# A change to a kernel

A Trainium2 kernel in Tile. Each change is traced through the code before it is run; then its result is given, and at the end why.

## The inputs

From the reference program:

~~~python
D_MODEL = 1024
BATCH = 1
SEQ = 256
DEPTH = 1
N_BRANCH = 4
BRANCH_WIDTH = 512
RWKV_HEADS = 8
RWKV_HEAD_DIM = BRANCH_WIDTH // RWKV_HEADS
RWKV_DECAY_RANK = 64
RWKV_ICL_RANK = 64
RWKV_VALUE_RANK = 32
RWKV_GATE_RANK = 128
RWKV_LNX_EPS = 64e-5
HGRN_HEADS = 4
HGRN_HEAD_DIM = BRANCH_WIDTH // HGRN_HEADS
MLSTM_HEADS = 4
MLSTM_HEAD_DIM = BRANCH_WIDTH // MLSTM_HEADS
CHUNK = 64
LRU_BLOCKS = 8
LRU_BLOCK_DIM = BRANCH_WIDTH // LRU_BLOCKS
LRU_C = 8.0
CONV_WIDTH = 4
N_EXPERTS = 32
TOP_K = 4
D_EXPERT = 1024
SWIGLU_LIMIT = 7.0
SWIGLU_ALPHA = 1.702
EXPERT_BLOCK = 128
D_PLE = 256
LN_EPS = 1e-5
NORM_EPS = 1e-6
DEEPNORM_ALPHA = (2 * DEPTH) ** 0.25
DEEPNORM_BETA = (8 * DEPTH) ** -0.25
RWKV_SPLITS = (BRANCH_WIDTH, BRANCH_WIDTH, BRANCH_WIDTH, RWKV_DECAY_RANK, RWKV_ICL_RANK, RWKV_GATE_RANK)
RWKV_COLS = 3 * BRANCH_WIDTH + RWKV_DECAY_RANK + RWKV_ICL_RANK + RWKV_GATE_RANK
HGRN_COLS = 4 * BRANCH_WIDTH
MLSTM_COLS = 4 * BRANCH_WIDTH + 2 * MLSTM_HEADS
~~~

The reference program's inputs, by name, type and shape:

~~~text
x: float32 [1, 256, 1024]
p: float32 [1, 1, 256, 256]
w_in_first: float32 [1024, 11016]
w_in_rest: float32 [0, 1024, 11048]
rwkv_mu: float32 [1, 1792]
rwkv_w0: float32 [1, 512]
rwkv_w2: float32 [1, 64, 512]
rwkv_a0: float32 [1, 512]
rwkv_a2: float32 [1, 64, 512]
rwkv_v0: float32 [0, 512]
rwkv_v2: float32 [0, 32, 512]
rwkv_g2: float32 [1, 128, 512]
rwkv_k_k: float32 [1, 512]
rwkv_k_a: float32 [1, 512]
rwkv_r_k: float32 [1, 8, 64]
rwkv_lnx_g: float32 [1, 512]
rwkv_lnx_b: float32 [1, 512]
hgrn_lower_bounds: float32 [1, 512]
hgrn_norm_w: float32 [1, 512]
mlstm_conv_w: float32 [1, 4, 1024]
mlstm_conv_b: float32 [1, 1024]
mlstm_i_bias: float32 [1, 4]
mlstm_f_bias: float32 [1, 4]
mlstm_norm_w: float32 [1, 512]
lru_conv_w: float32 [1, 4, 512]
lru_conv_b: float32 [1, 512]
lru_wx: float32 [1, 8, 64, 64]
lru_bx: float32 [1, 8, 64]
lru_wa: float32 [1, 8, 64, 64]
lru_ba: float32 [1, 8, 64]
lru_lambda: float32 [1, 512]
w_branch: float32 [1, 4, 512, 1024]
w_out: float32 [1, 1024, 1024]
ln1_g: float32 [1, 1024]
ln1_b: float32 [1, 1024]
router_w: float32 [1, 1024, 32]
router_b: float32 [1, 32]
expert_w_gu: float32 [1, 32, 1024, 2048]
expert_b_gu: float32 [1, 32, 2048]
expert_w_down: float32 [1, 32, 1024, 1024]
expert_b_down: float32 [1, 32, 1024]
ple_gate_w: float32 [1, 1024, 1024]
ple_proj_w: float32 [1, 256, 1024]
ln2_g: float32 [1, 1024]
ln2_b: float32 [1, 1024]
~~~

## The kernel

This version passes the check below. Parts that the changes do not touch are left out, as marked.

~~~python
import math
from contextlib import ExitStack
import numpy as np
import concourse.bass as bass
import concourse.tile as tile
from concourse import mybir
from concourse._compat import with_exitstack
F32 = mybir.dt.float32
F32R = mybir.dt.float32r
I32 = mybir.dt.int32
U32 = mybir.dt.uint32
AF = mybir.ActivationFunctionType
ALU = mybir.AluOpType
AX = mybir.AxisListType
PSUM = bass.MemoryType.PSUM
D = 1024
T = 256
# ... lines 18 to 34 left out
    out += cols("hf", H0 + 512) + cols("hq", H0) + rows("hi", H0 + 1024) + rows("hg", H0 + 1536)
    out += [("mif0", [(M0 + 2048, 4), (None, 28), (M0 + 2052, 4)], (0, KT))]
    out += cols("mq", M0) + cols("mk", M0 + 512) + rows("mv", M0 + 1024) + rows("mo", M0 + 1536)
    out += cols("lx", L0) + cols("lg", L0 + 512)
    for n in range(4):
        out += cols("g%d" % n, G0 + n * D, D)
    return out
BLOCKS = _blocks()
BLK = {}
_o = 0
for _n, _c, _k in BLOCKS:
    BLK[_n] = (_o, sum(c for _, c in _c), _k[1] - _k[0])
    _o += BLK[_n][1] * BLK[_n][2]
WTOT = _o
PCN = [("mu", 14), ("w0", 4), ("a0", 4), ("kk", 4), ("ka", 4), ("rk", 4), ("hlb", 4), ("mcw", 32), ("mcb", 8),
       ("lcw", 16), ("lcb", 4), ("lbx", 4), ("lba", 4), ("lam", 4), ("ib", 1), ("fb", 1), ("l1g", 8), ("l1b", 8), ("rb", 1), ("hnw", 4), ("mnw", 4),
       ("lnxg", 4), ("lnxb", 4)]
PC = {}
_o = 0
for _n, _c in PCN:
    PC[_n] = _o
    _o += _c
NPC = _o
RW = {}
_o = 0
for _n, _c in [("ln2g", 1024), ("ln2b", 1024)]:
    RW[_n] = (_o, _c)
    _o += _c
# ... lines 63 to 74 stand in the diff
    p = np.arange(128)
    def put(name, v):
# ... lines 77 to 86 stand in the diff
    half = (p // 32) % 2
    put("eye32", np.arange(32)[None, :, None] == half[:, None, None] + 2 * np.arange(16)[None, None, :])
    sel = np.zeros((128, 4, 128))
    for h in range(4):
        sel[h, h] = -1.0
    put("sel", sel)
    put("sel3", p[:, None] % 32 == np.arange(32)[None, :])
    put("tri", p[:, None] <= p[None, :])
    lv = np.zeros((128, len(LEVELS), 64), np.int32)
    s, t = p[:, None] % 64, np.arange(64)[None, :]
# ... lines 97 to 103 stand in the diff
        self.t, self.n = t, cols // self.G
        self.used = np.zeros(self.n, bool)
        self.freed = np.zeros(self.n, np.int64)
        self.now, self.live, self.peak, self.tight, self.low = 1, {}, 0, False, False
    def get(self, shape, dt=F32):
        n = int(np.prod(shape[1:]))
        g = -(-n // self.G)
        if g > self.n:
            return None
        w = np.lib.stride_tricks.sliding_window_view(np.where(self.used, 1 << 60, self.freed), g).max(axis=1)
        if not self.tight:
            edge = np.flatnonzero(np.diff(np.concatenate([[True], self.used, [True]]).astype(int)))
            for a, b in edge.reshape(-1, 2):
                w[a:max(a, b - g + 1)] = [(b - a - g if v < self.now - AGE else v + (1 << 30)) for v in w[a:max(a, b - g + 1)]]
        if self.tight:
            B = self.B
            if g >= B:
                w = np.where(np.arange(len(w)) % B, 1 << 60, w)
            else:
                whole = np.repeat(~self.used[:self.n // B * B].reshape(-1, B).any(axis=1), B)
                whole = np.append(whole, np.zeros(self.n - len(whole), bool))
                w = w + np.where(np.lib.stride_tricks.sliding_window_view(whole, g).any(axis=1), 1 << 40, 0)
        if self.low:
            w = np.where(w < 1 << 60, w >> 40 << 40, w) + np.arange(len(w))
        o = int(np.argmin(w))
        if w[o] >= 1 << 60:
            return None
        self.used[o:o + g] = True
# ... lines 132 to 140 left out
    def blocks(self):
        return int((~self.used[:self.n // self.B * self.B].reshape(-1, self.B).any(axis=1)).sum())
# ... lines 143 to 167 left out
def hybrid_kernel(ctx: ExitStack, tc: tile.TileContext, xT, x, w_in, pc_d, rows_d, cn_d, lv_d, wa2, g2, lrub, w_br,
                  w_out, rw_d, w_gu, b_gu, w_dn, b_dn, pT, w_pg, w_pp, out, dbg=None):
    nc = tc.nc
    V, G, S, PE, SY = nc.vector, nc.gpsimd, nc.scalar, nc.tensor, nc.sync
# ... lines 172 to 174 left out
    more = []
    late, clock = [], [0]
    def al(shape, dt=F32):
        while True:
            for a in [ar] + [a for a, _ in more]:
                ap = a.get(shape, dt)
                if ap is not None:
                    return ap
            if not late:
                break
            release(late.pop(0)[1])
        t = sl.get(F32)
        more.append((Arena(t, 2048), t))
        return more[-1][0].get(shape, dt)
# ... lines 189 to 197 left out
    def fr(*aps):
        for ap in aps:
            release(ap)
    def fr_later(*aps):
        late.extend((clock[0] + LAG, ap) for ap in aps)
# ... lines 203 to 211 left out
    def bank():
        assert banks, "no bank"
        i = banks.pop(0)
        t = psp.tile([128, 512], F32, name="bank%d" % i, tag="bank%d" % i)
        bank_of[id(t)] = i, t
        return t
    def done_with(*ts):
        for t in ts:
            banks.append(bank_of.pop(id(t))[0])
    def flat(a):
        n = len(a.shape) - 1
        return a if n == 1 else a.rearrange({2: "p a b -> p (a b)", 3: "p a b c -> p (a b c)",
                                             4: "p a b c d -> p (a b c d)"}[n])
    def fetch(src, shape, dt=F32):
        t = al(shape, dt)
        SY.dma_start(flat(t) if len(src.shape) == 2 else t, src)
        return t
    def in_slot(t, shape):
        n = int(np.prod(shape[1:]))
# ... lines 231 to 241 left out
    def pump():
        while st["next"] < len(stream):
# ... lines 244 to 284 left out
            else:
                SY.dma_start(flat(ready[key]) if len(src.shape) == 2 else ready[key], src)
# ... lines 287 to 293 left out
    def split(src, lo_eng=None):
        n = int(np.prod(src.shape[1:]))
# ... lines 296 to 299 left out
        S.copy(hi, src)
# ... lines 301 to 303 left out
        PE.matmul(o, a[0], b[0], start=first, stop=False)
        PE.matmul(o, a[0], b[1], start=False, stop=False)
        PE.matmul(o, a[1], b[0], start=False, stop=last)
# ... lines 307 to 312 left out
    def z_unit(key, off, m, last, use, name, half=None, mate=None):
        v = {}
        def pre():
            wt = ready[key]
            if key == "xw0":
# ... lines 318 to 320 left out
                for k in range(0, KT, n):
                    kk = slice(k, k + n)
                    if not last:
                        S.copy(xh[:, kk], xin[:, kk])
                        V.tensor_sub(xl[:, kk], xin[:, kk], xh[:, kk])
                    S.copy(hi[:, kk], wt[:, kk, off:off + m])
# ... lines 327 to 356 left out
    def z_tok(name, use):
        v = {}
        for i in range(2):
            key = name + str(i)
            want_block(key)
            for k0 in (0, 2):
# ... lines 363 to 366 left out
                def mm(i=i, k0=k0, key=key):
# ... lines 368 to 370 left out
                    for k in range(2):
                        kk = 4 * i + k0 + k
                        for t in range(2):
                            tt = slice(t * 128, t * 128 + 128)
# ... lines 375 to 383 left out
    def C(name):
        o, n = CN[name]
        return lz["cn"][:, o:o + n] if o < KEPT else lz["cn2"][:, o - KEPT:o - KEPT + n]
# ... lines 387 to 390 left out
    def col3(a, w):
        return a.rearrange("p (c o) -> p c o", o=1).to_broadcast([128, a.shape[1], w])
# ... lines 393 to 407 left out
    def to_channels(n, ytok, gain, more=None):
        y = new_y(n)
        for c2 in range(2):
            p = [bank(), bank()]
            for c in range(2):
                for t in range(2):
                    o = (2 * c2 + c) * 128
                    PE.transpose(p[c][:, t * 128:t * 128 + 128], ytok[t][:, o:o + 128], C("ident"))
            if more is not None:
                yield from more(c2, p, y)
                continue
            for c in range(2):
                i = 2 * c2 + c
                S.activation(y[1][:, i], p[c][:, :T], AF.Copy, scale=P(gain, i))
# ... lines 422 to 427 left out
        if dbg is not None and name in dbg:
            for t in range(2):
                SY.dma_start(dbg[name][t * 128:t * 128 + 128], ys[t])
    def rsqrt(a):
        G.tensor_tensor(a, a, lz["half"].to_broadcast(list(a.shape)), op=ALU.pow)
    def head_norm(y, eps, width, mean):
# ... lines 434 to 436 left out
        if mean:
            V.tensor_reduce(sm[:, 0], yv, axis=AX.X, op=ALU.add)
            V.tensor_scalar_mul(sm[:, 0], sm[:, 0], 1.0 / width)
            V.tensor_sub(yv, yv, hb(sm[:, 0], width))
        y2 = al([128, 512])
        S.activation(y2, y, AF.Square)
        yield
        va = sm[:, 1]
        V.tensor_reduce(va, hv(y2, width), axis=AX.X, op=ALU.add)
        V.tensor_scalar(va, va, 1.0 / width, eps, op0=ALU.mult, op1=ALU.add)
        rsqrt(va)
        yield
        V.tensor_mul(yv, yv, hb(va, width))
        fr(sm, y2)
        yield
    Z = {}
    def dest(name):
        if name not in Z:
            Z[name] = b4()
        return Z[name]
    def shifted(z, i, o):
        m = P("mu", i)
        S.activation(o, z, AF.Copy, scale=Z["omu"][:, i:i + 1])
        V.scalar_tensor_tensor(o[:, 1:], z[:, :T - 1], m, o[:, 1:], op0=ALU.mult, op1=ALU.add)
    def use_xw(c, z):
        if c == 0:
            Z["omu"] = al([128, 14])
            V.tensor_scalar(Z["omu"], pcs("mu", 14), -1.0, 1.0, op0=ALU.mult, op1=ALU.add)
        Z["xw" + str(c)] = al([128, T])
        shifted(z, 12 + c, Z["xw" + str(c)])
    z_units("xw", 2, use_xw)
# ... lines 468 to 473 stand in the diff
        G.memset(smask[:, :, 0:1], 0.0)
        yield from until("xw1")
        xwa, xg = Z["xw0"], Z["xw1"]
        S.activation(xwa[:64], xwa[:64], AF.Tanh)
        S.activation(xg, xg, AF.Sigmoid)
        yield
        sw, av = b4(), b4()
        for c2 in range(2):
            p = [bank(), bank()]
            for c in (0, 1):
                cc = slice((2 * c2 + c) * 128, (2 * c2 + c) * 128 + 128)
                for q in range(2):
                    PE.matmul(p[q][:, c * T:c * T + T], lz["wa2"][64 * q:64 * q + 64, cc], xwa[64 * q:64 * q + 64],
                              start=True, stop=True)
            for q, (o, b0) in enumerate(((sw, "w0"), (av, "a0"))):
                for c in (0, 1):
                    S.activation(o[:, 2 * c2 + c], p[q][:, c * T:c * T + T], AF.Sigmoid, bias=P(b0, 2 * c2 + c))
            done_with(*p)
            yield
        fr(xwa, lz["wa2"])
        Lp, Lx = b4(), b4()
        for c in range(4):
            V.tensor_tensor_scan(Lp[:, c], flat(smask), sw[:, c], 0.0, op0=ALU.mult, op1=ALU.add)
        yield
        G.tensor_sub(Lx, Lp, sw)
        fr(sw, smask)
        ka1 = al([128, 4])
        G.tensor_scalar(ka1, pcs("ka", 4), -1.0, 1.0, op0=ALU.mult, op1=ALU.add)
        eL, eLx, emL = b4(), b4(), b4()
        S.activation(eL, Lp, AF.Exp, scale=-KAPPA)
        yield
        S.activation(emL, Lp, AF.Exp, scale=KAPPA)
        S.activation(eLx, Lx, AF.Exp, scale=-KAPPA)
        fr(Lp, Lx)
        yield from until("k3")
        zk = Z["k"]
        kk, sq, rn = b4(), b4(), b4()
        V.tensor_mul(kk, zk, PB("kk"))
        kp = b4()
        for c in range(4):
            S.activation(kp[:, c], av[:, c], AF.Identity, scale=P("ka", c), bias=ka1[:, c:c + 1])
        fr(ka1)
        yield
        G.tensor_mul(kp, kp, zk)
        S.activation(sq, kk, AF.Square)
        yield
# ... lines 520 to 526 stand in the diff
        yield
        BK_t = sl.get(F32)
        BK = in_slot(BK_t, [128, 4, 512]).rearrange("p c (n i s) -> p c n i s", n=4, i=2)
        AR_t = sl.get(F32)
        AR = in_slot(AR_t, [128, 4, 512]).rearrange("p c (n i s) -> p c n i s", n=4, i=2)
        def ch(t):
            return t.rearrange("p c (n s) -> p (c n) s", s=64)
        def pick(t, i):
            return t.rearrange("p c n i s -> p (c n) i s")[:, :, i, :]
        V.tensor_scalar_max(rn, rn, 1e-12)
        G.tensor_mul(pick(BK, 1), ch(kp), ch(emL))
        for c in range(8):
            q = slice(c % 2 * 128, c % 2 * 128 + 128)
            V.reciprocal(rn[:, c // 2, q], rn[:, c // 2, q])
            yield
        V.tensor_mul(kk, kk, rn)
        fr(rn)
        yield
        yield from until("r3")
        zr = Z["r"]
        V.tensor_mul(av, av, kk)
        G.tensor_mul(pick(AR, 1), ch(zr), ch(eL))
        V.tensor_mul(pick(BK, 0), ch(av), ch(emL))
        yield
        V.tensor_mul(pick(AR, 0), ch(kk), ch(eLx))
        eLc = al([128, 4, 4])
        G.tensor_copy(eLc, eL.rearrange("p c (n s) -> p c n s", s=64)[:, :, :, 63])
        fr(av, kk, zk, emL, eLx, eL)
        yield
        MA, MR = [[al([128, 2, 4, 64]) for c in range(4)] for i in range(2)]
        rmask = C("rmask").rearrange("p (o s) -> p o s", o=1).to_broadcast([128, 4, 128])
        hn = [m.rearrange("p h n s -> p (h n) s") for m in MA]
        nbd = dram.tile([2, 32, 32, 32], F32, name="nbd")
        G.tensor_mul(zr, zr, PB("rk"))
        G.tensor_mul(zr, zr, kp)
# ... lines 562 to 565 left out
                             hn[c][32 * d:32 * d + 32, :, 32 * d:32 * d + 32])
        for c in range(4):
            p = [bank(), bank()]
            for n in range(4):
                for j in range(2):
                    q = slice(64 * j, 64 * j + 64)
                    PE.matmul(p[j][:, n * 128:n * 128 + 128], flat(BK[q, c, n]), flat(AR[q, c, n]), start=True,
                              stop=True)
            for j in range(2):
                pj = p[j].rearrange("p (n s) -> p n s", n=4)
                for i, m in enumerate((MA, MR)):
                    s = slice(64 * i, 64 * i + 64)
                    V.tensor_mul(m[c][:, j], pj[:, :, s], rmask[:, :, s])
            done_with(*p)
            if c:
                nb_out(c - 1)
            yield
        nb_out(3)
        NB = al([128, 32, 32])
        for d in range(2):
            for half in range(2):
                q = (d * 2 + half) * 32
                SY.dma_start(NB[q:q + 32], nbd[d])
        X, prd = al([128, 32, 16]), al([128, 31, 16])
        G.tensor_copy(X, C("eye32").rearrange("p (a b) -> p a b", a=32))
        yield
        yield from until("v3")
        vp = Z["v"]
# ... lines 594 to 600 stand in the diff
        BKt_t = sl.get(F32)
        BKt = in_slot(BKt_t, [128, 4, 512])
        VS = []
        def token_major():
            for n in range(4):
                p = bank()
                for c in range(4):
                    PE.transpose(p[:, c * 128:c * 128 + 128], flat(BK[:, c, n]), C("ident"))
                S.copy(BKt[:, n], p)
                done_with(p)
                yield
                p = bank()
                for c in range(4):
                    if n:
                        PE.transpose(p[:, c * 128:c * 128 + 128], vp[:, c, 64 * n - 64:64 * n + 64], C("ident"))
                    else:
                        PE.matmul(p[64:128, c * 128:c * 128 + 128], vp[:, c, 0:64], C("ident"), start=True, stop=True)
                VS.append(al([128, 512]))
                S.copy(VS[n][64:128], p[64:128])
                done_with(p)
                yield
        tm = token_major()
        for i in range(31):
            m, a = 31 - i, i // 2 + 1
            G.tensor_mul(prd[:, :m, :a], NB[:, i, i + 1:].rearrange("p (t o) -> p t o", o=1).to_broadcast([128, m, a]),
                         X[:, i:i + 1, :a].to_broadcast([128, m, a]))
            G.tensor_sub(X[:, i + 1:, :a], X[:, i + 1:, :a], prd[:, :m, :a])
            if i % 3 == 2:
                next(tm, None)
                yield
        XT = al([128, 16, 32])
        G.tensor_copy(XT, X.rearrange("p i k -> p k i"))
        fr_later(NB, X, prd)
        for _ in tm:
            yield
        sl.free(BK_t)
        fr(vp)
        YT = al([64, 32, 64])
        XQ = al([64, 32, 32])
        X11, Q = XQ[0:32], XQ[32:64]
        G.memset(YT[32:64, :, 0:32], 0.0)
        xtd = dram.tile([2, 32, 16, 2, 32], F32, name="xtd")
        for d in range(2):
            for half in range(2):
                q = (d * 2 + half) * 32
                SY.dma_start(xtd[d, :, :, half], XT[q:q + 32])
# ... lines 647 to 658 stand in the diff
            yield
        V.transpose(X11, YT[0:32, :, 0:32])
        yield
        yield
        for i in range(2):
            p = bank()
            for b in range(16):
                PE.matmul(p[32:64, b * 32:b * 32 + 32], hn[2 * i + b // 8][0:32, b % 8, 32:64], X11[:, i * 16 + b],
                          start=True, stop=True)
            V.tensor_copy(Q[:, i * 16:i * 16 + 16], p[32:64].rearrange("p (b s) -> p b s", b=16))
            done_with(p)
        fr(*MA)
        yield
        for i in range(2):
            p = bank()
            for b in range(16):
                PE.matmul(p[0:32, b * 32:b * 32 + 32], Q[:, i * 16 + b], YT[32:64, i * 16 + b, 32:64],
                          start=True, stop=True)
            V.tensor_scalar_mul(YT[0:32, i * 16:i * 16 + 16, 32:64], p[0:32].rearrange("p (b s) -> p b s", b=16), -1.0)
            done_with(p)
# ... lines 679 to 685 stand in the diff
            fr(r0)
            yield from head_norm(y, 64e-5, 64, True)
            yA.append(y)
        def ungated(c2, p, y):
            cc = slice(2 * c2, 2 * c2 + 2)
            yc, pg = al([128, 2, T]), bank()
            for c in range(2):
                i = 2 * c2 + c
                S.activation(yc[:, c], p[c][:, :T], AF.Identity, scale=P("lnxg", i), bias=P("lnxb", i))
                PE.matmul(pg[:, c * T:c * T + T], lz["g2"][:, i * 128:i * 128 + 128], Z["xw1"], start=True, stop=True)
            done_with(*p)
            G.tensor_add(yc, yc, zr[:, cc])
            yield
            V.tensor_mul(yc, yc, pg.rearrange("p (c t) -> p c t", c=2))
            done_with(pg)
            S.copy(y[1][:, cc], yc)
            yield
            V.tensor_sub(y[2][:, cc], yc, y[1][:, cc])
            fr(yc)
        fin = None
        for n in range(4):
            rhs = VS[n][0:64]
# ... lines 708 to 747 stand in the diff
            for h in range(8):
                PE.matmul(py[64 * (n % 2):64 * (n % 2) + 64, h * 64:h * 64 + 64], MR[h // 2][:, h % 2, n],
                          VS[n][:, h * 64:h * 64 + 64], start=True, stop=True)
            if n % 2:
                y = al([128, 512])
                S.copy(y, py)
                done_with(py)
                if n == 1:
                    fin = finish(0, y, r0)
                else:
                    for _ in fin:
                        yield
                    fin = finish(1, y, r0)
            if n == 2:
                next(fin, None)
            yield
            if fin is not None:
                next(fin, None)
        for _ in fin:
            yield
        sl.free(AR_t)
        sl.free(BKt_t)
        fr(state, YT, eLc, *MR, *VS)
        dump("yA", yA)
        yield from to_channels(0, yA, None, ungated)
        fr(zr, Z["xw1"], lz["g2"])
    z_units("hf", 4, lambda c, z: S.copy(dest("hf")[:, c], z))
    z_units("hq", 4, lambda c, z: S.copy(dest("hq")[:, c], z))
# ... lines 776 to 781 left out
    z_tok("hi", use_tok("hi", AF.Copy))
    z_tok("hg", use_tok("hg", AF.Copy))
    def hgrn():
# ... lines 785 to 797 left out
        S.activation(ta, ta, AF.Exp, scale=-1.0)
        S.activation(tb, zf, AF.Exp, scale=-1.0)
        yield
        G.tensor_scalar_min(tb, tb, 1e18)
        S.activation(ta, ta, AF.Ln, bias=1.0)
        V.scalar_tensor_tensor(hP, zf, 0.0, ta, op0=ALU.min, op1=ALU.subtract)
        yield
        for c in range(4):
            S.activation(tb[:, c], tb[:, c], AF.Ln, scale=lb[:, c:c + 1], bias=1.0)
        yield
        S.activation(hk, zf, AF.Sigmoid, scale=-1.0)
# ... lines 809 to 821 left out
        def prods(b, k, q):
            p = bank()
            for t in range(2):
                for h in range(4):
                    o = slice((t * 4 + h) * 64, (t * 4 + h) * 64 + 64)
                    for g in range(2):
                        gg = slice(t * 128 + g * 64, t * 128 + g * 64 + 64)
                        PE.matmul(p[64 * g:64 * g + 64, o], k[:, h, gg], q[:, h, gg], start=True, stop=True)
            i = LEVELS.index(b)
            V.copy_predicated(near, lz["lv"][:, i:i + 1, :].to_broadcast([128, 8, 64]), hv(p, 64))
# ... lines 832 to 835 left out
        while b <= 128:
# ... lines 837 to 841 left out
            if b < 128:
                n = 512 // b
                G.tensor_add(two(hS, 0), two(hS, 0), two(hP, 1)[:, :, b - 1:b].to_broadcast([128, n, b]))
                V.tensor_add(two(hP, 1), two(hP, 1), two(hP, 0)[:, :, b - 1:b].to_broadcast([128, n, b]))
# ... lines 846 to 861 left out
        for t in range(2):
            G.memset(att[t][64:128, :, 0:64], 0.0)
            S.copy(att[t][0:64, :, 64:128], p[64 * t:64 * t + 64, 0:256].rearrange("p (h c) -> p h c", h=4))
            for g in range(2):
                gg = slice(64 * g, 64 * g + 64)
# ... lines 867 to 871 left out
        S.copy(att[2], hv(p))
# ... lines 873 to 882 left out
        for t in range(2):
            p = bank()
            for h in range(4):
                o = p[:, h * 128:h * 128 + 128]
                cc = slice(h * 128, h * 128 + 128)
# ... lines 888 to 901 left out
    def conv(z, acc, w, nt, c, bias):
        S.activation(acc, z, AF.Identity, scale=P(w, 3 * nt + c), bias=P(bias, c))
# ... lines 904 to 914 left out
    def use_mv(t, z):
# ... lines 916 to 918 left out
        S.copy(Z["mv"][:, t, :, 0:128], hv(z))
    z_tok("mv", use_mv)
    z_tok("mo", use_tok("mo", AF.Sigmoid))
    def mlstm():
# ... lines 923 to 927 left out
        S.activation(lf4[32:36], lf4[32:36], AF.Exp, scale=-1.0)
        S.activation(lf4[32:36], lf4[32:36], AF.Ln, bias=1.0)
        V.scalar_tensor_tensor(lf4[32:36], i4[32:36], 0.0, lf4[32:36], op0=ALU.min, op1=ALU.subtract)
        S.copy(lf4[0:4], lf4[32:36])
        yield
        one4 = C("ones")[0:4, 0:1].to_broadcast([4, 256])
# ... lines 934 to 937 left out
        S.copy(R4[32:36], F4[0:4])
# ... lines 939 to 942 left out
        for t in range(2):
            PE.transpose(p[:, t * 36:t * 36 + 36], R4[:, t * 128:t * 128 + 128], C("ident")[0:36, 0:36])
        S.copy(gm, p[:, :72].rearrange("p (t r) -> p t r", t=2))
        done_with(p)
        S.activation(emt, gm[:, :, 32:36], AF.Exp, scale=-1.0)
        W0, W1 = b4(), al([128, 4, 128])
        for h2 in range(2):
            p = bank()
            for j in range(2):
                PE.matmul(p[:, j * T:j * T + T], C("sel")[0:4, (2 * h2 + j) * 128:(2 * h2 + j) * 128 + 128], G4[0:4],
# ... lines 953 to 962 left out
        tri = C("tri").rearrange("p (o t) -> p o t", o=1).to_broadcast([128, 4, 128])
# ... lines 964 to 978 left out
        for h2 in range(2):
# ... lines 980 to 983 left out
            hh = slice(2 * h2, 2 * h2 + 2)
# ... lines 985 to 991 left out
        V.scalar_tensor_tensor(W1, hv(p), SC, W1, op0=ALU.mult, op1=ALU.mult)
# ... lines 993 to 997 left out
        for t in range(2):
            p = [bank(), bank()]
            pv = [a[:, 0:258].rearrange("p (h v) -> p h v", h=2) for a in p]
            for h in range(4):
                o = pv[h // 2][:, h % 2]
# ... lines 1003 to 1008 left out
            for a in range(2):
                S.activation(den[:, 2 * a:2 * a + 2], pv[a][:, :, 128:129], AF.Abs)
            V.tensor_max(flat(den), flat(den), emt[:, t])
            V.reciprocal(den, den)
            for a in range(2):
                V.tensor_mul(hv(y)[:, 2 * a:2 * a + 2], pv[a][:, :, 0:128], den[:, 2 * a:2 * a + 2].to_broadcast([128, 2, 128]))
# ... lines 1015 to 1018 left out
            G.tensor_mul(y, y, mo[:, t])
            yC.append(y)
        fr(W0, W1, mv, mo, emt)
        yield
        dump("yC", yC)
        yield from to_channels(2, yC, "mnw")
    z_units("lx", 4, lambda c, z: conv(z, dest("lx")[:, c], "lcw", 4, c, "lcb"))
    z_units("lg", 4, lambda c, z: S.activation(dest("lg")[:, c], z, AF.Gelu_apprx_tanh))
    def lru():
        yield from until("hf0")
        lam = pcs("lam", 4)
        lt = [al([128, 4]) for i in range(4)]
        S.activation(lt[0], lam, AF.Abs)
        S.activation(lt[0], lt[0], AF.Exp, scale=-1.0)
        G.tensor_scalar_add(lt[1], lt[0], 2.0)
        V.reciprocal(lt[1], lt[1])
        G.tensor_mul(lt[0], lt[0], lt[1])
        G.tensor_mul(lt[1], lt[0], lt[0])
        G.memset(lt[2], 1.0 / 17)
        for k in range(15, 0, -2):
            G.tensor_mul(lt[2], lt[2], lt[1])
            G.tensor_scalar_add(lt[2], lt[2], 1.0 / k)
        G.tensor_mul(lt[2], lt[2], lt[0])
        G.tensor_scalar_mul(lt[2], lt[2], 2.0)
        G.tensor_scalar_min(lt[3], lam, 0.0)
        G.tensor_sub(lt[3], lt[3], lt[2])
        nla, nln = al([128, 4]), al([128, 4])
        G.tensor_scalar_mul(nla, lt[3], 8.0)
# ... lines 1047 to 1060 stand in the diff
            if c % 2:
                yield
        G.tensor_mul(gx, gx, xc)
        fr(lrub_s, xc)
        la, u1 = b4(), b4()
        for c in range(4):
            S.activation(u1[:, c], ga[:, c], AF.Tanh, scale=nln[:, c:c + 1])
        yield
        for c in range(4):
            S.activation(la[:, c], ga[:, c], AF.Exp, scale=nla[:, c:c + 1])
        yield
        V.tensor_scalar_add(ga, u1, 1.0)
        for c in range(8):
            q = slice(c % 2 * 128, c % 2 * 128 + 128)
            V.reciprocal(ga[:, c // 2, q], ga[:, c // 2, q])
            yield
        G.tensor_mul(u1, u1, ga)
        yield
        S.activation(u1, u1, AF.Sqrt, scale=2.0)
        yield
        G.memset(u1[:, :, 0:1], 1.0)
        V.tensor_mul(gx, gx, u1)
        fr(ga, u1)
        lh = b4()
        yield
        for c in range(4):
            V.tensor_tensor_scan(lh[:, c], la[:, c], gx[:, c], 0.0, op0=ALU.mult, op1=ALU.add)
        fr(la, gx, nla, nln)
# ... lines 1089 to 1093 left out
        S.copy(y[1], lh)
# ... lines 1095 to 1113 left out
    def branch_units(n, ds=range(4)):
        first, final = n == ORD[0], n == ORD[3]
        for d2 in ds:
            key = "b%d%d" % (n, d2 // 2)
            if d2 % 2 == 0:
                want(key, w_br[n, :, 2048 * (d2 // 2):2048 * (d2 // 2) + 2048], [128, 2, 1024])
# ... lines 1120 to 1124 left out
            def mm(d2=d2, v=v):
# ... lines 1126 to 1128 left out
                for j in range(2):
                    for c in range(4):
                        o = slice((j * 4 + c) * 128, (j * 4 + c) * 128 + 128)
                        mm3(p[:, j * T:j * T + T], (hi[:, o], lo[:, o]), (yh[:, c], yl[:, c]), c == 0, c == 3)
                sl.free(t)
            def post(d2=d2, v=v):
                pv = v["p"].rearrange("p (j t) -> p j t", j=2)
                dd = slice(2 * d2, 2 * d2 + 2)
# ... lines 1137 to 1139 left out
                if first:
                    V.tensor_mul(m, sg, pv)
                else:
                    V.tensor_mul(sg, sg, pv)
# ... lines 1144 to 1146 left out
                if final:
# ... lines 1148 to 1151 left out
                    S.copy(mh, m)
# ... lines 1153 to 1160 left out
    def out_units():
# ... lines 1162 to 1166 left out
        def mm(ds, parts, last):
            for t, o, n in parts:
                tt = slice(t * 128, t * 128 + 128)
# ... lines 1170 to 1180 left out
        for q in range(4):
            want("wo%d" % q, w_out[256 * q:256 * q + 256].rearrange("(k p) c -> p k c", p=128), [128, 2, 1024])
# ... lines 1183 to 1218 left out
    lz["pc"] = fetch(pc_d, [128, NPC])
    lz["half"] = al([128, 1])
    G.memset(lz["half"], -0.5)
    lz["wa2"] = fetch(wa2, [128, W])
    st["ahead"] = 3
    pump()
    lz["cn"] = fetch(cn_d[:, 0:KEPT], [128, KEPT])
    lz["cn2"] = fetch(cn_d[:, KEPT:NCN], [128, NCN - KEPT])
    lz["lv"] = fetch(lv_d, [128, len(LEVELS), 64], I32)
    lz["g2"] = fetch(g2, [128, W])
# ... lines 1229 to 1234 left out
    for u in range(-2, L + 1):
# ... lines 1236 to 1244 left out
        if u >= 1:
# ... lines 1246 to 1248 left out
            if units[u - 1][4] == LATE:
                ar.tight = ar.low = True
                st["ahead"], st["slots"] = 1 << 30, 4
                lz["x1"] = [fetch(x[t * 128:t * 128 + 128], [128, D]) for t in range(2)]
                lz["rsup"] = ohp.tile([128, 256], F32R, name="rsup", bufs=1)
                S.copy(lz["rsup"][:, 0:128], C("sup"))
                S.copy(lz["rsup"][:, 128:256], C("ones"))
                lz["rw"] = fetch(rw_d, [128, KT, NE])
                ar.low = False
            if units[u - 1][4] == "g0_7":
# ... lines 1259 to 1263 left out
                for j, src in enumerate((b_gu[:, 0:D], b_gu[:, D:2 * D], b_dn)):
                    SY.dma_start(lz["bias"][j * NE:j * NE + NE], src)
                lz["pT"] = fetch(pT, [128, 2, T])
# ... lines 1267 to 1292 left out
    def turned(t):
        for k2 in range(4):
            for j in range(2):
                o = (2 * k2 + j) * 128
                PE.transpose(tp[k2][:, j * T + t * 128:j * T + t * 128 + 128], x1[t][:, o:o + 128], C("ident"))
# ... lines 1298 to 1309 left out
    def gained(o, p, k2):
        for j in range(2):
            k = 2 * k2 + j
            if j:
                S.activation(o[:, k], p[:, j * T:j * T + T], AF.Identity, scale=P("l1g", k), bias=P("l1b", k))
# ... lines 1315 to 1317 left out
    def residual(t):
        for j in range(2):
            p = bank()
            for k in range(4):
                PE.transpose(p[:, k * 128:k * 128 + 128], xT1[:, 4 * j + k, t * 128:t * 128 + 128], C("ident"))
            S.activation(moe[t][:, j * 512:j * 512 + 512], p, AF.Copy, scale=ALPHA)
# ... lines 1324 to 1336 left out
    for t in range(2):
        PE.matmul(pl[:, t * NE:t * NE + NE], lgT[:, t * 128:t * 128 + 128], C("sel3"), start=True, stop=True)
# ... lines 1339 to 1341 left out
    def select(i):
        ses[i] = al([3 * NE, 2 * CAP])
        G.tensor_copy(ses[i].rearrange("p (e s) -> p e s", e=2), col3(C("sel3")[:, 2 * i:2 * i + 2], CAP)[0:3 * NE])
    bias, early = lz["bias"], []
    def biased(p, se, c0, b0):
# ... lines 1347 to 1349 left out
        bs = slice(b0, b0 + NE)
        PE.matmul(p, se[bs], bias[bs, c0 % D:c0 % D + 512], start=True, stop=False)
    iota = C("iota")
    def over(a, n):
        return a.rearrange("p t (o j) -> p t o j", o=1).to_broadcast([128, 2, n, a.shape[2]])
# ... lines 1355 to 1367 left out
    V.tensor_tensor(oh4, iota[:, 0:NE].rearrange("p (t e o) -> p t e o", t=1, o=1).to_broadcast([128, 2, NE, 4]),
                    over(f8[:, :, 0:4], NE), op=ALU.is_equal)
    with nc.allow_low_precision(reason="every sum is 0 or 1"):
        V.tensor_reduce(mk, oh4, axis=AX.X, op=ALU.add)
# ... lines 1372 to 1377 left out
    V.tensor_sub(e4, m8[:, :, 0:4], m8[:, :, 0:1].to_broadcast([128, 2, 4]))
# ... lines 1379 to 1382 left out
    def weigh():
        V.tensor_reduce(sm, e4, axis=AX.X, op=ALU.add)
        V.reciprocal(sm, sm)
        V.tensor_mul(e4, e4, sm.to_broadcast([128, 2, 4]))
        V.tensor_mul(oh4, oh4, over(e4, NE))
        V.tensor_reduce(gw, oh4, axis=AX.X, op=ALU.add)
        fr(m8, i8, f8, e4, sm, oh4)
    def gather(q):
        oh = ohp.tile([128, 2, 4, CAP], F32R, name="oh")
        io = iota[:, 1:1 + CAP].rearrange("p (o s) -> p o s", o=1).to_broadcast([128, 4, CAP])
# ... lines 1393 to 1398 left out
        for k2 in range(KT // 2):
            p = bank()
            for j in range(2):
                k = 2 * k2 + j
                for t in range(2):
                    for i in range(2):
                        PE.matmul(p[:, j * 256:j * 256 + 256], x1s[t][1 + i][:, k * 128:k * 128 + 128], flat(oh[:, t]),
# ... lines 1406 to 1418 left out
        for e2 in range(2):
            for t in range(2):
                PE.transpose(p[:, (e2 * 2 + t) * 128:(e2 * 2 + t) * 128 + 128], flat(pg[:, t, 2 * e2:2 * e2 + 2]),
                             C("ident"))
        S.copy(pgT, p.rearrange("p (a b c) -> p a b c", a=2, b=2))
# ... lines 1424 to 1429 left out
    def swiglu(g_, u_, s_, pg):
        V.tensor_scalar_min(g_, pg[0], 7.0)
        S.activation(s_, g_, AF.Sigmoid, scale=1.702)
        V.tensor_scalar(u_, pg[1], -7.0, 7.0, op0=ALU.max, op1=ALU.min)
        V.tensor_mul(g_, g_, s_)
        V.scalar_tensor_tensor(u_, u_, 1.0, g_, op0=ALU.add, op1=ALU.mult)
# ... lines 1436 to 1460 left out
    def ending(ex, lhs, se, pgT):
        ps, ys, bs = [bank(), bank()], [], slice(2 * NE, 3 * NE)
        part = [slice(h * 256, h * 256 + 256) for h in range(2)]
# ... lines 1464 to 1473 left out
        for h in range(2):
# ... lines 1475 to 1480 left out
            S.copy(ys[h], ps[h][:, 0:256])
# ... lines 1482 to 1486 left out
    def pair(i, filler):
# ... lines 1488 to 1494 left out
        def turn(j):
            p = bank()
            for f in range(4):
                PE.transpose(p[:, f * 128:f * 128 + 128], us[j][:, f * 128:f * 128 + 128], C("ident"))
            S.copy(hT[:, 4 * j:4 * j + 4], p.rearrange("p (f s) -> p f s", f=4))
# ... lines 1500 to 1533 left out
        for j in range(2):
# ... lines 1535 to 1542 left out
            S.copy(y, p)
# ... lines 1544 to 1546 left out
    def ple(j):
        cc = slice(j * 512, j * 512 + 512)
# ... lines 1549 to 1575 left out
    def overflow(e, ec, blk_no):
        s0 = 1 + CAP + blk_no * OB
        em = al([128, NE])
        V.tensor_scalar(em, iota[:, 0:NE], ec, None, op0=ALU.is_equal)
# ... lines 1580 to 1582 left out
        V.tensor_mul(tmp[0:3 * NE], C("sel3")[0:3 * NE], em[0:3 * NE])
        V.tensor_reduce(col[0:3 * NE, 0:1], tmp[0:3 * NE], axis=AX.X, op=ALU.add)
        V.tensor_copy(se[:, 0:OB], col[0:3 * NE, 0:1].to_broadcast([3 * NE, OB]))
        oh = ov["oh"]
        pg = al([128, 2, 4 * CAP])
        for t in range(2):
            V.tensor_mul(tmp, rk[:, t], em)
            V.tensor_reduce(col[:, 0:1], tmp, axis=AX.X, op=ALU.add)
            V.tensor_mul(tmp, gw[:, t], em)
            V.tensor_reduce(col[:, 1:2], tmp, axis=AX.X, op=ALU.add)
            V.tensor_scalar(oh[:, t, 0:OB], iota[:, s0:s0 + OB], col[:, 0:1], None, op0=ALU.is_equal)
            V.tensor_scalar_mul(pg[:, t, 0:OB], oh[:, t, 0:OB], col[:, 1:2])
        xg = al([128, KT, 4 * CAP])
        for k in range(KT):
# ... lines 1597 to 1601 left out
            S.activation(xg[:, k, 0:OB], p[:, 0:OB], AF.Identity, scale=P("l1g", k), bias=P("l1b", k))
        pgT = al([128, 2, 2, 128])
        p = some()
        for t in range(2):
            PE.transpose(p[0:OB, t * 128:t * 128 + 128], pg[:, t, 0:OB], C("ident"))
        S.copy(pgT[0:OB, 0], p[0:OB, 0:256].rearrange("p (b c) -> p b c", b=2))
# ... lines 1608 to 1614 left out
        for j in range(2):
            pq = []
            for half in range(2):
                p = some()
                bs = slice(half * NE, half * NE + NE)
                PE.matmul(p[0:OB], se[bs, 0:OB], bias[bs, j * 512:j * 512 + 512], start=True, stop=False)
                w = dyn(w_gu, slice(half * D + j * 512, half * D + j * 512 + 512))
# ... lines 1622 to 1629 left out
            for f in range(4):
                PE.transpose(p[:, f * 128:f * 128 + OB], up_[0:OB, f * 128:f * 128 + 128], C("ident")[0:OB, 0:OB])
            S.copy(hT[:, 4 * j:4 * j + 4, 0:OB], p.rearrange("p (f s) -> p f s", f=4)[:, :, 0:OB])
            fr(ga_, up_, sg_)
        y = al([128, D])
        for j in range(2):
            cc = slice(j * 512, j * 512 + 512)
# ... lines 1637 to 1642 left out
            S.copy(y[0:OB, cc], p[0:OB])
# ... lines 1644 to 1651 left out
        ob.extend(bank() for i in range(6))
# ... lines 1653 to 1668 left out
    for i in range(NE // 2):
        if i == 1:
# ... lines 1671 to 1674 left out
            V.tensor_reduce(cmx, p[0:1, 0:NE], axis=AX.X, op=ALU.max)
# ... lines 1676 to 1687 left out
        def filler(i=i):
            if i == 0:
                st["keep"] = 5
            if i == NE // 2 - 2:
                for name in ("ln2g", "ln2b"):
                    wide[name] = al([128, D])
                    for j in range(2):
                        cc = slice(j * 512, j * 512 + 512)
                        p = bank()
                        PE.matmul(p, narrow["one"], narrow[name][:, cc], start=True, stop=True)
                        S.copy(wide[name][:, cc], p)
# ... lines 1699 to 1717 left out
    for t, j in ((0, 1), (0, 0), (1, 0), (1, 1)):
        m, cc = m2[t], slice(j * 512, j * 512 + 512)
        o = moe[t][:, cc]
        if (t, j) == (0, 1):
            S.activation(o, o, AF.Identity, scale=m[:, 2:3], bias=m[:, 3:4])
            G.tensor_mul(o, o, wide["ln2g"][:, cc])
            G.tensor_add(o, o, wide["ln2b"][:, cc])
        else:
            V.scalar_tensor_tensor(o, o, m[:, 0:1], wide["ln2g"][:, cc], op0=ALU.subtract, op1=ALU.mult)
            V.scalar_tensor_tensor(o, o, m[:, 2:3], wide["ln2b"][:, cc], op0=ALU.mult, op1=ALU.add)
        (S if (t, j) == (0, 1) else SY).dma_start(out[t * 128:t * 128 + 128, cc], o)
def _layout(i):
    f = np.ascontiguousarray
    w = i["w_in_first"].reshape(KT, 128, -1)
    parts = []
    for _, segs, (k0, k1) in BLOCKS:
        cols = [w[k0:k1, :, o:o + n] if o is not None else np.zeros((k1 - k0, 128, n), w.dtype) for o, n in segs]
        blk = np.concatenate(cols, axis=2)
        parts.append(blk.transpose(1, 0, 2).reshape(128, -1))
    w_in = np.concatenate(parts, axis=1)
    def ch(a):
        return a.reshape(-1, 128).T
    def col4(a, q=0):
        o = np.zeros((128, 1), a.dtype)
        o[q:q + 4, 0] = a.reshape(-1)
        return o
    def col(a):
        return np.concatenate([a.reshape(-1, 1), np.zeros((128 - a.size, 1), a.dtype)])
    pc = np.concatenate(
        [ch(i["rwkv_mu"]), ch(i["rwkv_w0"]), ch(i["rwkv_a0"]), ch(i["rwkv_k_k"]), ch(i["rwkv_k_a"]), ch(i["rwkv_r_k"]),
         ch(i["hgrn_lower_bounds"]), ch(i["mlstm_conv_w"]), ch(i["mlstm_conv_b"]), ch(i["lru_conv_w"]),
         ch(i["lru_conv_b"]), ch(i["lru_bx"]), ch(i["lru_ba"]), ch(i["lru_lambda"]), col4(i["mlstm_i_bias"]),
# ... lines 1750 to 1767 stand in the diff
        w_pp=f(i["ple_proj_w"][0]))
_INS = ["xT", "x", "w_in", "pc_d", "rows_d", "cn_d", "lv_d", "wa2", "g2", "lrub", "w_br", "w_out", "rw_d", "w_gu",
        "b_gu", "w_dn", "b_dn", "pT", "w_pg", "w_pp"]
def kernel(**inputs):
    import concourse.bacc as bacc
    from concourse.bass_utils import run_bass_kernel_spmd
    laid = _layout({k: np.asarray(v) for k, v in inputs.items()})
    nc = bacc.Bacc("TRN2", target_bir_lowering=False, num_devices=1)
    arrays, args = {}, []
    for name in _INS:
        a = np.ascontiguousarray(laid[name])
        arrays["in_" + name] = a
        args.append(nc.dram_tensor("in_" + name, a.shape, mybir.dt.from_np(a.dtype), kind="ExternalInput").ap())
    out = nc.dram_tensor("out_0", (T, D), F32, kind="ExternalOutput").ap()
    with tile.TileContext(nc) as tc:
        hybrid_kernel(tc, *args, out)
    r = run_bass_kernel_spmd(nc, [arrays], core_ids=[0])
    return np.asarray(r.results[0]["out_0"]).reshape(1, T, D)
~~~

## The check

Each version is built for the chip and then run in the instruction-level simulator with its race detector on. The run must end, and the outputs must be finite and agree with the reference within bounds. A version can fail by a data race, a semaphore race, a deadlock, NaN or inf, wrong values, a read of memory that it has not written, or a refusal by the build. The simulator fills memory that was never written with NaN and refuses most reads of bytes that still belong to an earlier tile. Tile gives a tile its slot at its first write; tiles of one tag take their slots in the order in which the code first writes them, while other ready work may be reordered; a deadlock over slots is found when the kernel is built.

## Change 1, to the kernel above

~~~diff
--- before.py
+++ after.py
@@ -63,12 +63,12 @@
 NRW = _o
 CN = {}
 _o = 0
-for _n, _c in [("ident", 128), ("iota", 257), ("sel3", 32), ("bones", 128), ("sup", 128), ("ones", 128), ("hones", 2),
+for _n, _c in [("ident", 128), ("iota", 257), ("sel3", 32), ("sup", 128), ("ones", 128),
                ("rmask", 128), ("eye32", 512), ("sel", 4 * 128), ("tri", 128)]:
     CN[_n] = (_o, _c)
     _o += _c
 NCN = _o
-KEPT = CN["bones"][0]
+KEPT = CN["sup"][0]
 LEVELS = (0, 1, 2, 4, 8, 16, 32)
 def _constants():
     c = np.zeros((128, NCN), np.float32)
@@ -77,10 +77,8 @@
         o, n = CN[name]
         c[:, o:o + n] = np.asarray(v, np.float32).reshape(128, n)
     put("ident", np.eye(128))
-    put("bones", p[:, None] // 64 == p[None, :] // 64)
     put("sup", p[:, None] < p[None, :])
     put("ones", np.ones((128, 128)))
-    put("hones", p[:, None] // 64 == np.arange(2)[None, :])
     s, t = p % 64, p % 64
     put("rmask", np.where(p[None, :] < 64, s[:, None] < t[None, :], s[:, None] <= t[None, :]))
     put("iota", np.broadcast_to(np.arange(257), (128, 257)))
@@ -97,7 +95,7 @@
     for i, b in enumerate(LEVELS):
         lv[:, i] = (s // b % 2 == 0) & (t // b == s // b + 1) if b else s == t
     return c, lv.reshape(128, -1)
-AGE = 13
+AGE = 12
 class Arena:
     G, B = 32, 2048 // 32
     def __init__(self, t, cols):
@@ -468,6 +466,10 @@
     z_units("k", 4, lambda c, z: shifted(z, 4 + c, dest("k")[:, c]))
     z_units("r", 4, lambda c, z: shifted(z, c, dest("r")[:, c]))
     z_units("v", 4, lambda c, z: shifted(z, 8 + c, dest("v")[:, c]))
+    def head_sums(o, a):
+        for j in range(2):
+            q = slice(64 * j, 64 * j + 64)
+            PE.matmul(o[q], C("ones")[q, 0:64], a[q], start=True, stop=True)
     def rwkv():
         smask = al([128, 4, 64])
         G.memset(smask, 1.0)
@@ -520,7 +522,7 @@
         for c2 in range(2):
             p = bank()
             for c in (0, 1):
-                PE.matmul(p[:, c * T:c * T + T], C("bones"), sq[:, 2 * c2 + c], start=True, stop=True)
+                head_sums(p[:, c * T:c * T + T], sq[:, 2 * c2 + c])
             S.activation(rn[:, 2 * c2:2 * c2 + 2], p.rearrange("p (c t) -> p c t", c=2), AF.Sqrt)
             done_with(p)
         fr(sq)
@@ -594,7 +596,7 @@
         for c2 in range(2):
             p, cc = bank(), slice(2 * c2, 2 * c2 + 2)
             for c in range(2):
-                PE.matmul(p[:, c * T:c * T + T], C("bones"), zr[:, 2 * c2 + c], start=True, stop=True)
+                head_sums(p[:, c * T:c * T + T], zr[:, 2 * c2 + c])
             V.tensor_mul(zr[:, cc], vp[:, cc], p.rearrange("p (c t) -> p c t", c=2))
             done_with(p)
         yield
@@ -647,12 +649,17 @@
         fr_later(XT)
         for d in range(2):
             SY.dma_start(YT[32 * d:32 * d + 32, :, 32 * d:32 * d + 32], xtd[d].rearrange("b k h i -> (k h) b i"))
+        def heads(a, j):
+            return a.rearrange("p (c j v) -> p c j v", c=4, j=2)[:, :, j]
+        def pairs(p, j):
+            return p[64 * j:64 * j + 64, 0:256].rearrange("p (c v) -> p c v", c=4)
         def akv_of(n):
             p = bank()
             for h in range(8):
-                PE.matmul(p[0:64, h * 64:h * 64 + 64], MA[h // 2][64:128, h % 2, n], VS[n][64:128, h * 64:h * 64 + 64],
+                PE.matmul(pairs(p, h % 2)[:, h // 2], MA[h // 2][64:128, h % 2, n], VS[n][64:128, h * 64:h * 64 + 64],
                           start=True, stop=True)
-            S.copy(VS[n][0:64], p[0:64])
+            for j in range(2):
+                S.copy(heads(VS[n][0:64], j), pairs(p, j))
             done_with(p)
         for n in range(4):
             akv_of(n)
@@ -679,7 +686,6 @@
         fr(XQ)
         yield
         yA = []
-        bd = C("bones").rearrange("p (o v) -> p o v", o=1).to_broadcast([128, 4, 128])
         state = r0 = py = None
         def finish(t, y, r0):
             V.tensor_add(y, y, r0)
@@ -708,40 +714,40 @@
             if n % 2 == 0:
                 r0 = al([128, 512])
             if n:
-                p = bank()
+                p = [bank(), bank()]
                 for c in range(4):
-                    PE.matmul(p[:, c * 128:c * 128 + 128], flat(AR[:, c, n]), state[:, c], start=True, stop=True)
-                V.tensor_add(rhs, p[0:64], rhs)
-                S.copy(r0[64 * (n % 2):64 * (n % 2) + 64], p[64:128])
-                done_with(p)
+                    for j in range(2):
+                        q = slice(64 * j, 64 * j + 64)
+                        PE.matmul(p[j][:, c * 64:c * 64 + 64], flat(AR[q, c, n]), state[q, c], start=True, stop=True)
+                for j in range(2):
+                    pj = p[j][:, 0:256].rearrange("p (c v) -> p c v", c=4)
+                    V.tensor_add(heads(rhs, j), pj[0:64], heads(rhs, j))
+                    S.copy(heads(r0[64 * (n % 2):64 * (n % 2) + 64], j), pj[64:128])
+                done_with(*p)
             else:
                 G.memset(r0[0:64], 0.0)
             yield
             p = bank()
             for h in range(8):
-                PE.matmul(p[0:64, h * 64:h * 64 + 64], YT[:, h * 4 + n], rhs[:, h * 64:h * 64 + 64],
-                          start=True, stop=True)
-            V.tensor_scalar_mul(VS[n][0:64], p[0:64], -1.0)
+                PE.matmul(pairs(p, h % 2)[:, h // 2], YT[:, h * 4 + n], rhs[:, h * 64:h * 64 + 64], start=True, stop=True)
+            V.tensor_scalar_mul(heads(rhs, 0), pairs(p, 0), -1.0)
+            S.activation(heads(rhs, 1), pairs(p, 1), AF.Copy, scale=-1.0)
             done_with(p)
-            if n < 3:
-                elm = al([128, 4, 128])
-                G.tensor_mul(elm, eLc[:, :, n:n + 1].to_broadcast([128, 4, 128]), bd)
             yield
             if n < 3:
                 p = bank()
-                for c in range(4):
-                    PE.matmul(p[:, c * 128:c * 128 + 128], BKt[:, n, c * 128:c * 128 + 128],
-                              VS[n][:, c * 128:c * 128 + 128], start=True, stop=True)
-                sn = al([128, 4, 128])
-                pv = p.rearrange("p (c v) -> p c v", c=4)
+                for h in range(8):
+                    o = h * 64
+                    PE.matmul(pairs(p, h % 2)[:, h // 2], BKt[:, n, o:o + 64], VS[n][:, o:o + 64], start=True, stop=True)
+                sn = al([128, 4, 64])
+                pv, el = p[:, 0:256].rearrange("p (c v) -> p c v", c=4), eLc[:, :, n:n + 1].to_broadcast([128, 4, 64])
                 if n:
                     V.tensor_add(sn, pv, state)
-                    V.tensor_mul(sn, sn, elm)
-                    fr(state)
+                    V.tensor_mul(sn, sn, el)
+                    fr_later(state)
                 else:
-                    V.tensor_mul(sn, pv, elm)
+                    V.tensor_mul(sn, pv, el)
                 done_with(p)
-                fr(elm)
                 state = sn
             if n % 2 == 0:
                 py = bank()
@@ -1047,14 +1053,16 @@
         G.tensor_scalar_mul(nln, lt[3], -8.0)
         fr(*lt)
         yield from until("lx2")
-        lrub_s = fetch(lrub, [128, 8, 128])
+        lrub_s = fetch(lrub, [128, 8, 64])
         yield from until("lx3", "lg3", "g1_2")
         xc = Z["lx"]
         gx, ga = b4(), b4()
         for c in range(4):
             p = bank()
-            PE.matmul(p[:, :T], lrub_s[:, c], xc[:, c], start=True, stop=True)
-            PE.matmul(p[:, T:], lrub_s[:, 4 + c], xc[:, c], start=True, stop=True)
+            for i in range(2):
+                for j in range(2):
+                    q = slice(64 * j, 64 * j + 64)
+                    PE.matmul(p[q, i * T:i * T + T], lrub_s[q, 4 * i + c], xc[q, c], start=True, stop=True)
             S.activation(gx[:, c], p[:, :T], AF.Sigmoid, bias=P("lbx", c))
             S.activation(ga[:, c], p[:, T:], AF.Sigmoid, bias=P("lba", c))
             done_with(p)
@@ -1750,18 +1758,15 @@
          col4(i["mlstm_f_bias"], 32), ch(i["ln1_g"]), ch(i["ln1_b"]), col(i["router_b"]),
          ch(i["hgrn_norm_w"]), ch(i["mlstm_norm_w"]), ch(i["rwkv_lnx_g"]), ch(i["rwkv_lnx_b"])], axis=1)
     rows = np.concatenate([i["ln2_g"].reshape(-1), i["ln2_b"].reshape(-1)])[None]
-    bd = np.zeros((128, 2, 4, 128), i["lru_wx"].dtype)
-    for a, n in enumerate(("lru_wx", "lru_wa")):
-        for g in range(8):
-            o = 64 * (g % 2)
-            bd[o:o + 64, a, g // 2, o:o + 64] = i[n][0, g]
+    bd = np.stack([i[n][0].reshape(4, 2, 64, 64).transpose(1, 2, 0, 3).reshape(128, 4, 64) for n in ("lru_wx", "lru_wa")],
+                  axis=1)
     cn, lv = _constants()
     x = i["x"][0]
     wb = i["w_branch"][0].reshape(4, 4, 128, 8, 128).transpose(0, 2, 3, 1, 4).reshape(4, 128, 4096)
     return dict(
         xT=f(x.T.reshape(KT, 128, T).transpose(1, 0, 2)), x=f(x), w_in=f(w_in), pc_d=f(pc), rows_d=f(rows), cn_d=cn,
         lv_d=lv, wa2=f(np.concatenate([i["rwkv_w2"][0], i["rwkv_a2"][0]], axis=0)), g2=f(i["rwkv_g2"][0]),
-        lrub=f(bd.reshape(128, 8, 128)), w_br=f(wb), w_out=f(i["w_out"][0]),
+        lrub=f(bd.reshape(128, 8, 64)), w_br=f(wb), w_out=f(i["w_out"][0]),
         rw_d=f(i["router_w"][0].reshape(KT, 128, NE).transpose(1, 0, 2)), w_gu=f(i["expert_w_gu"][0]),
         b_gu=f(i["expert_b_gu"][0]), w_dn=f(i["expert_w_down"][0]), b_dn=f(i["expert_b_down"][0]),
         pT=f(i["p"][0, 0].T.reshape(2, 128, T).transpose(1, 0, 2)), w_pg=f(i["ple_gate_w"][0]),
~~~

### Trace

1. The hunks in order.
- Constants: `bones` and `hones` are removed, `KEPT = CN["sup"][0]`.
- `AGE` goes from 13 to 12, a placement rule of the arena.
- New `head_sums`: two matmuls with K=64, M=64, N=256 into partitions `q` of one bank, used for `sq` and for `zr`.
- New views `heads` and `pairs`; `akv_of` writes head h to partitions 64*(h%2), columns (h//2)*64.
- `bd` and `elm` are removed.
- The `AR` × `state` product uses two banks, with K=64.
- The `YT` product is evacuated by VectorE and by ScalarE.
- `state` shrinks to [128, 4, 64] and is released by `fr_later(state)`.
- The LRU weights shrink to [128, 8, 64], with four matmuls per bank and a new host layout.

2. Constant offsets. Before: ident 128 + iota 257 + sel3 32 = 417 = `CN["bones"][0]`. After: `CN["sup"][0]` = 417, so `KEPT` is unchanged. `sup` sits at cn2 columns 0 to 127 and `ones` at 128 to 255, written by `fetch(cn_d[:, KEPT:NCN], ...)`. `bones` was in cn2 as well, so `head_sums` reads a tile with the same lifetime as the operand it replaces. No printed line still names `bones` or `hones`. The release of cn2 is in lines left out.

3. `head_sums`, values. For j=0: `C("ones")[0:64, 0:64]` transposed times `a[0:64]` gives, in each of output partitions 0 to 63, the sum over partitions 0 to 63. For j=1 the same holds on 64 to 127. That equals the block-diagonal product with `bones`. With c=0,1 the columns 0 to 255 and 256 to 511 are written on all 128 partitions before `S.activation(rn[...], p..., AF.Sqrt)` reads the bank. Each matmul has `start=True, stop=True`, so cleared bits cost nothing: the data stays and nothing accumulates later.

4. `head_sums`, legality. For j=1 both inputs start at partition 64 and the output starts at partition 64, tile position (64, 64). The Trainium skill's page "TensorE: Matmul & The Clock Gate" asks that the tile position match those start partitions at 0, 32, 64 or 96, which holds.

5. `head_sums`, bank conflict. Do j=0 (row tile 0) and j=1 (row tile 64) collide in the one bank `p`? Nothing but queue order separates them, and matmuls in different row groups run concurrently. The Trainium skill's page "PSUM — Partial Sum Buffer" quotes the vendor that different row tiles may not access one bank at the same time. It also reports the measured error for row tiles writing one bank × quadrant, and states that different quadrants of one bank may be accessed together. Four matmuls per bank:
- c=0, j=0: row tile 0, quadrants 0 and 1, columns 0 to 255.
- c=0, j=1: row tile 64, quadrants 2 and 3, columns 0 to 255.
- c=1, j=0: row tile 0, quadrants 0 and 1, columns 256 to 511.
- c=1, j=1: row tile 64, quadrants 2 and 3, columns 256 to 511.

Each quadrant is written from one row tile only, since `o[q]` and `a[q]` use the same `q`. Under the bank × quadrant rule this is clean; under the vendor's whole-bank wording it is a conflict. This stays the open risk.

6. The LRU matmuls have that same pattern: `p[q, i*T:i*T+T]` from `lrub_s[q, 4*i+c]` and `xc[q, c]`, output quadrants tied to the row tile. Layout: `reshape(4, 2, 64, 64)` indexes (c, j, in, out); `transpose(1, 2, 0, 3)` gives (j, in, c, out), so partition = 64j + in. Stacking on axis 1 gives [128, 2, 4, 64], flattened to index 4a + c. Block g = 2c + j, matching the old `o = 64 * (g % 2)`, `g // 2`. All of `p` is written before both sigmoids.

7. `akv_of`. All eight matmuls take K from partitions 64 to 127, one row tile, with column tiles 0 and 64. h=0 writes p[0:64, 0:64], h=1 p[64:128, 0:64], h=7 p[64:128, 192:256]. `heads(VS[n][0:64], j)[:, c]` is columns c*128 + j*64, equal to h*64 for h = 2c + j. The copy for j=1 reads PSUM partitions 64 to 127 and writes SBUF partitions 0 to 63 on ScalarE, both quadrant-aligned starts with 64 partitions. Both copies together fill all 512 columns of `VS[n][0:64]`; columns 256 to 511 of `p` are never read.

8. State update, n=0 to 2. Head h: `BKt[:, n, 64h:64h+64]` transposed times `VS[n][:, 64h:64h+64]`, K=128, output [64 channels of h, 64 values] at partitions 64*(h%2), block h//2. The old code formed [128, 128] per pair and kept the diagonal blocks through `bd`; the diagonal block j of pair c is this product. `pv = p[:, 0:256]` is written in full. `eLc[:, c, n]` is per channel partition 64j + k, the same factor that `elm` carried on the diagonal. n=0: `sn = pv * el`. n=1, 2: `sn = (pv + state) * el`. n=3 skips. `V.tensor_mul(sn, sn, el)` has two SBUF inputs, both starting at partition 0, and the others have one PSUM input.

9. State read, n=1 to 3. `flat(AR[q, c, n])` is [64, 128], `state[q, c]` is [64, 64], the output `p[j][:, c*64:c*64+64]` spans 128 partitions. Here both row tiles write all four quadrants, and `p = [bank(), bank()]` gives each its own bank. Output rows 0 to 63 are the i=0 part, added into `heads(rhs, j)`; rows 64 to 127 go to `heads(r0[...], j)`. n=1 fills r0[64:128] after the memset of r0[0:64] at n=0; n=2 fills r0[0:64] of a new tile and n=3 its upper half. VectorE and ScalarE read different quadrants of `p[j]`, and Tile orders two engines on one PSUM tile in any case.

10. Bank count. At n=1 and n=3, `py` is held while two more banks are taken, one more than before. The total and the other users' holdings are in lines left out; pairs of banks are taken elsewhere in this function.

11. The `YT` product. `YT[:, h*4+n]` is [64, 64] at partitions 0 to 63, one row tile for all eight. The matmuls read `rhs`, then `V.tensor_scalar_mul(heads(rhs, 0), ...)` and `S.activation(heads(rhs, 1), ..., scale=-1.0)` overwrite disjoint columns of it; both depend on the matmuls through `p` and through `rhs`. The sign and the positions equal those of the old single multiply.

12. Releases. `fr_later(state)` receives the old tile at n=1 and n=2, before `state = sn`, so the final `fr(state, ...)` frees only the tile of n=2. Its last readers are already traced at that point. Removing `elm` drops a GpSimd read of `eLc`; `eLc` comes from `G.tensor_copy` and VectorE now depends on it directly. `AGE` only changes which free granules are chosen, and SBUF use shrinks.

13. Weighing. The values follow the old algebra in steps 3, 6, 8, 9 and 11, and no read of unwritten memory was found. The riskiest new access is the pair of row tiles writing one bank in `head_sums` and the LRU loop; `PE.matmul(o[q], C("ones")[q, 0:64], a[q], ...)` keeps each row tile in its own quadrants, which closes it at bank × quadrant granularity. A whole-bank rule would give a race, the first alternative, with bank exhaustion second. The forecast is a pass.

Verdict before the run: it passes the check (chance of passing: 72 in 100).

### Result

The version passed the check.

## Why change 1 passed

A near version failed with a data race:

~~~text
PsumBankConflict: PSUM bank conflict (core 0): PE WRITE(bank4_2212) and the earlier PE WRITE(bank4_2212) both use PSUM bank 4, partitions 0-31, and nothing orders them: the earlier instruction is PE instruction #1355 and engine PE is only synchronized with PE instructions through #1318. PSUM collision: two Tensor Engine matmuls from different row tiles (stationary operands at SBUF partitions 0 and 64, tiling mode 64x128) write the same PSUM bank quadrant (partitions 0-127 and 0-127) without ordering. The PE array runs different row tiles of one tiling mode concurrently; on trn2 this is NRT error 1004 (PSUM_COLLISION) at 4 or more fp32 columns per matmul and silently wrong sums at 1-2 columns [cut]
~~~

From that version to this one:

~~~diff
--- before.py
+++ after.py
@@ -96,5 +96,5 @@
         lv[:, i] = (s // b % 2 == 0) & (t // b == s // b + 1) if b else s == t
     return c, lv.reshape(128, -1)
-AGE = 13
+AGE = 12
 class Arena:
     G, B = 32, 2048 // 32
@@ -715,12 +715,14 @@
                 r0 = al([128, 512])
             if n:
-                p = bank()
+                p = [bank(), bank()]
                 for c in range(4):
                     for j in range(2):
-                        o, q = (2 * c + j) * 64, slice(64 * j, 64 * j + 64)
-                        PE.matmul(p[:, o:o + 64], flat(AR[q, c, n]), state[q, c], start=True, stop=True)
-                V.tensor_add(rhs, p[0:64], rhs)
-                S.copy(r0[64 * (n % 2):64 * (n % 2) + 64], p[64:128])
-                done_with(p)
+                        q = slice(64 * j, 64 * j + 64)
+                        PE.matmul(p[j][:, c * 64:c * 64 + 64], flat(AR[q, c, n]), state[q, c], start=True, stop=True)
+                for j in range(2):
+                    pj = p[j][:, 0:256].rearrange("p (c v) -> p c v", c=4)
+                    V.tensor_add(heads(rhs, j), pj[0:64], heads(rhs, j))
+                    S.copy(heads(r0[64 * (n % 2):64 * (n % 2) + 64], j), pj[64:128])
+                done_with(*p)
             else:
                 G.memset(r0[0:64], 0.0)
~~~

The change splits K=128 block-diagonal products into pairs of K=64 matmuls at SBUF partitions 0 and 64. The deciding rule: two matmuls from different row tiles of one tiling mode must not write the same PSUM bank quadrant unordered. The message states it, and the Trainium skill's page "PSUM — Partial Sum Buffer" reports it as measured on trn2.

The weakest place is the `AR` × `state` product. `flat(AR[q, c, n])` is [64, 128], so each output covers all 128 partitions whichever `q` is used. The near version wrote both row tiles into one `p = bank()`, at columns `(2 * c + j) * 64`. Disjoint columns did not help: the message shows stationary operands at partitions 0 and 64, mode 64x128, both outputs on partitions 0-127 of bank 4. It names no source line, but both writes go to one tile, `bank4_2212`, and the j=0 and j=1 matmuls of this loop match those operands and outputs. They are the only matmuls that differ between the two versions; the other difference, `AGE`, is a placement rule of the arena. `p = [bank(), bank()]` with `p[j][:, c * 64:c * 64 + 64]` gives each row tile its own bank.

`head_sums` and the LRU loop do share a bank, but `o[q]` and `a[q]` use one `q`, so the row tiles write disjoint quadrants. The simulator accepts that. The vendor sentence cited in step 5 names the whole bank, wider than the message; this pattern on a chip is not run.

The trace in hindsight. Step 9 decided it: "both row tiles write all four quadrants, and `p = [bank(), bank()]` gives each its own bank", the line that the near version lacked. Step 13 ranked `head_sums` and the LRU loop as riskier and did not name this product.



The result settles the doubt of step 5 for the simulator: the check goes by bank × quadrant. It leaves the chip open. It also settles step 10: the extra bank was available at n=1 and n=3. Steps 2 (release of cn2), 10 (bank total) and 12 (placement under `AGE`, timing of `fr_later`) rested on left-out lines.

To carry over. When a K=128 block-diagonal matmul is split into K=64 matmuls at partitions 0 and 64, list the PSUM quadrants each output covers. Where outputs of different row tiles of one tiling mode share a quadrant, check that they go to different banks or are ordered by a wait or an explicit drain; disjoint columns of one bank are not enough.
